# A change to a kernel

A Trainium2 kernel in raw Bass. Each change is traced through the code before it is run; then its result is given, and at the end why.

## The inputs

From the reference program:

~~~python
D_MODEL = 1024
BATCH = 1
SEQ = 128
DEPTH = 2
DEC_BATCH = 1
DEC_SEQ = 256
PAST_LEN = 128
GRID_W = 64
EPS = 1e-6
CONV_CH = 512
CONV_WIDTH = 31
N_Q_HEADS = 8
N_KV_HEADS = 2
Q_PER_KV = N_Q_HEADS // N_KV_HEADS
HEAD_DIM = 128
Q_BLOCK = 128
ROPE_THETA = 10000.0
ATTN_WIDTH = N_Q_HEADS * HEAD_DIM
KV_WIDTH = N_KV_HEADS * HEAD_DIM
IN0_WIDTH = 2 * CONV_CH + ATTN_WIDTH + 2 * KV_WIDTH
OUT0_WIDTH = CONV_CH + ATTN_WIDTH
SPLIT0 = [CONV_CH, 2 * CONV_CH, 2 * CONV_CH + ATTN_WIDTH, 2 * CONV_CH + ATTN_WIDTH + KV_WIDTH]
RET_HEADS = 8
RET_DK = 128
RET_DV = 256
RET_CHUNK = 128
RET_QK_WIDTH = RET_HEADS * RET_DK
RET_V_WIDTH = RET_HEADS * RET_DV
IN1_WIDTH = 2 * RET_QK_WIDTH + 3 * RET_V_WIDTH
SPLIT1 = [RET_QK_WIDTH, 2 * RET_QK_WIDTH, 2 * RET_QK_WIDTH + RET_V_WIDTH, 2 * RET_QK_WIDTH + 2 * RET_V_WIDTH]
N_GROUPS = 4
EXPERTS_PER_GROUP = 4
N_EXPERTS = N_GROUPS * EXPERTS_PER_GROUP
EXPERT_FF = 512
TOP_K = 2
~~~

The reference program's inputs, by name, type and shape:

~~~text
x_prompt: float32 [1, 128, 1024]
x_sample: float32 [1, 256, 1024]
cache_k0: float32 [1, 2, 128, 128]
cache_v0: float32 [1, 2, 128, 128]
state_ret_fwd1: float32 [1, 8, 128, 256]
state_ret_bwd1: float32 [1, 8, 128, 256]
c: float32 [1, 1024]
c_ctx: float32 [1024]
norm_mix_g0: float32 [1024]
mod_w0: float32 [1024, 6144]
mod_b0: float32 [6144]
in_w0: float32 [1024, 2560]
conv_w0: float32 [31, 512]
conv_b0: float32 [512]
conv_norm_g0: float32 [512]
conv_norm_b0: float32 [512]
q_norm_g0: float32 [128]
k_norm_g0: float32 [128]
out_w0: float32 [1536, 1024]
norm_ffn_g0: float32 [1024]
moe_grp_w0: float32 [1024, 4]
moe_grp_b0: float32 [4]
moe_rtr_w0: float32 [4, 1024, 4]
moe_rtr_b0: float32 [4, 4]
moe_w_gate0: float32 [16, 1024, 512]
moe_w_up0: float32 [16, 1024, 512]
moe_w_down0: float32 [16, 512, 1024]
norm_mix_g1: float32 [1024]
mod_w1: float32 [1024, 6144]
mod_b1: float32 [6144]
in_w1: float32 [1024, 8192]
ret_decay_fwd1: float32 [8]
ret_decay_bwd1: float32 [8]
out_w1: float32 [2048, 1024]
norm_ffn_g1: float32 [1024]
moe_grp_w1: float32 [1024, 4]
moe_grp_b1: float32 [4]
moe_rtr_w1: float32 [4, 1024, 4]
moe_rtr_b1: float32 [4, 4]
moe_w_gate1: float32 [16, 1024, 512]
moe_w_up1: float32 [16, 1024, 512]
moe_w_down1: float32 [16, 512, 1024]
final_norm_g: float32 [1024]
~~~

## The kernel

This version passes the check below. Parts that the changes do not touch are left out, as marked.

~~~python
from contextlib import ExitStack
import numpy as np
import concourse.bass as bass
from concourse import mybir
F32 = mybir.dt.float32
I32 = mybir.dt.int32
U32 = mybir.dt.uint32
ALU = mybir.AluOpType
ACT = mybir.ActivationFunctionType
AX = mybir.AxisListType.X
P = 128
D = 1024
KD = D // P
TT = 3
NT = TT * P
# ... lines 16 to 22 stand in the diff
PAD = TAPS // 2
MODW, MODS = 2048, 4
CTX0 = PAD
# ... lines 26 to 29 left out
QH, KH, HD = 8, 2, 128
# ... lines 31 to 33 left out
NG, EG, NE = 4, 4, 16
PAIRS = NE // 2
FF = 512
CAP = 64
OVC = CAP // 2
OVS = (NT - CAP) // OVC
# ... lines 40 to 44 left out
BIG = 1e30
C_ID, C_ONE, C_IOTA, C_UPPER = 0, 128, 256, 320
C_DF, C_DB, C_MF, C_MB = 448, 576, 704, 832
# ... lines 48 to 54 stand in the diff
STEP_CHUNK = {"q": 0, "k": 2, "v": 4, "f": 8, "b": 12}
def plan_retention():
    def jobs(*steps):
        return [("job", s, t) for s in steps for t in range(TT)]
# ... lines 59 to 91 left out
STREAM, PLACE = [], []
# ... lines 93 to 106 left out
def plan_stream():
# ... lines 108 to 111 left out
    use = [("mod", 0, c) for c in range(MODS)] + [("in", 0, 0), ("in", 0, 1)]
# ... lines 113 to 118 left out
    for key in first:
# ... lines 120 to 124 left out
    for kind, step, _ in RET:
        key = ("in", 1, step) if kind == "job" else ("out", 1, step) if kind == "out" else None
        if key and key not in seen:
# ... lines 128 to 147 left out
GLU_BANK = ((6, 1, 2, 3), (0, 4, 5, 7))
SECOND_BANKS = ((5, 6), (3, 4), (7, 5))
BACK = ((0, 0), (1, 0), (0, 1), (2, 0), (1, 1), (2, 1))
# ... lines 151 to 160 stand in the diff
PLAIN = ("q0",)
STEPS1 = [st for kind, st, t in RET if kind == "job" and t == 0 and st not in PLAIN]
PAIR_NO = {st: n for n, st in enumerate(STEPS1)}
# ... lines 164 to 179 left out
def backbone_kernel(nc, x_in, cst, par, fgain, cache_k, cache_v, st_in, mod_w, in_w, out_w, w_gate,
                    w_up, w_down, y_out, new_k, new_v, st_out):
    with ExitStack() as ctx:
        def sb(name, shape, dt=F32):
            return ctx.enter_context(nc.sbuf_tensor(name, shape, dt))[:]
        def sem(name):
            return ctx.enter_context(nc.semaphore(name))
        PS = ctx.enter_context(nc.psum_tensor("PS", [P, 8, 512], F32))
        ring = sb("ring", [P, NRING * SLOT])
        x = sb("x", [P, TT, D])
        hT = sb("hT", [P, KD, NT])
        gate_row = sb("gate_row", [P, 2, D])
        C = sb("C", [P, C_ALL])
        V = sb("V", [P, V_ALL])
# ... lines 194 to 196 left out
        stat = sb("stat", [P, 64])
# ... lines 198 to 200 left out
        brow = sb("brow", [P, PAIRS], I32)
        AREA = LOW + 2 * SLOT
        area = sb("area", [P, AREA])
        ident, ones = C[:, C_ID:C_ID + P], C[:, C_ONE:C_ONE + P]
        eps = C[:, C_EPS:C_EPS + 1]
        iota_cap = C[:, C_IOTA:C_IOTA + CAP]
        iota4 = C[:, C_IOTA4:C_IOTA4 + 4]
# ... lines 208 to 224 left out
        hd = [nc.dram_tensor(f"hd{l}", [NT, D], F32).ap() for l in range(2)]
        yd = nc.dram_tensor("yd", [YROWS + OVS * UROWS, D], F32).ap()
        m = cutter((area, LOW))
        ysb, sgate, rs, key, lg = m(D), m(FF), m(10, TT), m(TT, 16), m(TT, 20)
# ... lines 229 to 236 stand in the diff
        parts = ysb[:, 0:NT].rearrange("p (a b) -> p a b", a=TT)
        diag_f = G.rearrange("p a b -> p (a b)").rearrange("p (c k j) -> p c k j", c=2, k=KD)
        hc = cutter((hT.rearrange("p a b -> p (a b)"), KD * NT))
        gT, gT_ov, y_ov = hc(KD, P), hc(KD, P), hc(D)
        over = y_ov[:, 0:TT * NE * OVS].rearrange("p (a b) -> p a b", b=OVS)
        more = y_ov[:, 512:512 + PAIRS * OVS].rearrange("p (a b) -> p a b", b=OVS)
# ... lines 243 to 286 left out
        par_loaded, x_loaded, cache_loaded = sem("par_loaded"), [sem(f"x_loaded{t}") for t in range(TT)], sem("cache_loaded")
        ring_loaded = [sem(f"ring_loaded{i}") for i in range(NSLOT + 1)]
        cond_ready, mod_mm, mod_copied, mod_col_mm, mod_ready, gain_ready = map(sem, (
            "cond_ready", "mod_mm", "mod_copied", "mod_col_mm", "mod_ready", "gain_ready"))
        sumsq, rms, xn_ready, xnT_mm, hT_dve, hT_act, x_ready = map(sem, (
            "sumsq", "rms", "xn_ready", "xnT_mm", "hT_dve", "hT_act", "x_ready"))
        diag_ready, gate_mm, gate_copied, proj_mm, out_slot, out_mm, out_add = map(sem, (
            "diag_ready", "gate_mm", "gate_copied", "proj_mm", "out_slot", "out_mm", "out_add"))
        sig_done, glu_done, qk_copied, qk_sq, qk_rms, qk_ready, qkT_mm, qkT_copied = map(sem, (
            "sig_done", "glu_done", "qk_copied", "qk_sq", "qk_rms", "qk_ready", "qkT_mm", "qkT_copied"))
        s_mm, s_max, exp_done, pr_ready, prT_mm, prT_copied, o_mm, o_copied, kv_out = map(sem, (
            "s_mm", "s_max", "exp_done", "pr_ready", "prT_mm", "prT_copied", "o_mm", "o_copied", "kv_out"))
        pad_zero, conv_pool, conv_dve, ln_mm, ln_var, ln_std, z_ready, zT_mm, aT_ready = map(sem, (
            "pad_zero", "conv_pool", "conv_dve", "ln_mm", "ln_var", "ln_std", "z_ready", "zT_mm", "aT_ready"))
        router_part, router_copied = sem("router_part"), sem("router_copied")
        router_mm, route_d, route_e, mem_ready, rank_mm, counts_ready, hback_mm, h_copied = map(sem, (
            "router_mm", "route_d", "route_e", "mem_ready", "rank_mm", "counts_ready", "hback_mm", "h_copied"))
        sel_ready, idx_mm, idx_ready, h_stored, gath_mm, gath_copied, egate_mm, eup_mm, silu_done, hid_ready = map(sem, (
            "sel_ready", "idx_mm", "idx_ready", "h_stored", "gath_mm", "gath_copied", "egate_mm", "eup_mm", "silu_done",
            "hid_ready"))
# ... lines 307 to 312 stand in the diff
        yd_filled, combined, selw_ready, selT_mm, selT_copied, y_gated, scat_mm, x_added = map(sem, (
            "yd_filled", "combined", "selw_ready", "selT_mm", "selT_copied", "y_gated", "scat_mm", "x_added"))
        g_loaded = [sem("g_loaded0"), sem("g_loaded1")]
        y1_back, y2_back = ([sem(f"y{i}_back{t}") for t in range(TT)] for i in (1, 2))
        expert_free = [sem("gate_free"), sem("up_free"), sem("down_free")]
        ov_pe, ov_act, ov_dve, ov_key, ov_stored = map(sem, ("ov_pe", "ov_act", "ov_dve", "ov_key", "ov_stored"))
        ov_picks = sem("ov_picks")
        dec_ready, mask_exp, mask_ready, job_copied, rope_done, turn_mm, turn_copied = map(sem, (
            "dec_ready", "mask_exp", "mask_ready", "job_copied", "rope_done", "turn_mm", "turn_copied"))
        kd_ready, rA_mm, smask_ready, st1_ready, rB_mm, yr_ready, yr_sq, yr_rms, mix_ready = map(sem, (
            "kd_ready", "rA_mm", "smask_ready", "st1_ready", "rB_mm", "yr_ready", "yr_sq", "yr_rms", "mix_ready"))
        mixT_mm, mixT_copied, stout_ready, state_out = map(sem, ("mixT_mm", "mixT_copied", "stout_ready", "state_out"))
        st_loaded = [sem("st_loaded0"), sem("st_loaded1")]
        y_ready, y_stored, fg_loaded = sem("y_ready"), sem("y_stored"), sem("fg_loaded")
        dve_chain, pool_chain = sem("dve_chain"), sem("pool_chain")
# ... lines 328 to 335 left out
        def cols(t):
            return slice(t * P, (t + 1) * P)
# ... lines 338 to 341 left out
        def wslot(i):
            kind, _, c = STREAM[i]
            wide = kind == "out" or (kind == "moe" and c % 6 >= 4)
# ... lines 345 to 360 left out
        def _(sp):
# ... lines 362 to 388 left out
            sp.dma_start(V[:, :], par).then_inc(par_loaded, 16)
            sp.dma_start(C[:, :], cst).then_inc(par_loaded, 16)
            for i, (kind, l, c) in enumerate(STREAM):
# ... lines 392 to 405 left out
                else:
                    if c == 0:
                        sp.wait_ge(x_ready, TT * (2 * l + 1))
# ... lines 409 to 423 left out
        def _(pe):
# ... lines 425 to 431 left out
            def modulation(l, chunks):
                for c in chunks:
# ... lines 434 to 438 left out
                    for kk in range(2):
                        for j in range(4):
                            mm = pe.matmul(PS[32 * j:32 * j + 32, mod_bank(g), :], cond[:, 2 * part + kk, :],
                                           wslot(i)[:, kk, j * 512:j * 512 + 512], start=part == 0 and kk == 0,
                                           stop=part == MODS - 1 and kk == 1)
                    mm.then_inc(mod_mm, 1)
                    if part == 0 and c and (l, c) != (0, MODS):
                        columns(l, g - 1)
# ... lines 447 to 468 stand in the diff
                    for half in range(2):
                        pe.matmul(PS[:, banks[2 * c + half], :], ones,
                                  diags[s][:, c, 4 * half:4 * half + 4, :].rearrange("p a b -> p (a b)"),
                                  start=True, stop=True).then_inc(gate_mm, 1)
            def project(lhs, rhs, out, order=range(KD), first=False):
                for n, k in enumerate(order):
                    if first:
                        pe.wait_ge(hT_dve if k < 4 else hT_act, k % 4 + 1)
# ... lines 477 to 488 left out
            for n in range(3 * TT):
# ... lines 490 to 495 left out
                project(lambda k: hT[:, k, cols(n % TT)], lambda k: wslot(i)[:, k, :], PS[:, n % 3, :]).then_inc(proj_mm, 1)
# ... lines 497 to 594 left out
            def experts(l):
                s = 2 * l + 1
                norm_turn(s)
# ... lines 598 to 604 stand in the diff
                for t in range(TT):
# ... lines 606 to 626 stand in the diff
                def here(c):
                    i = INDEX[("moe", l, c)]
                    arrived(pe, i)
# ... lines 630 to 724 left out
                def pair(p):
                    g, direct = base + p, p >= DIRECT
                    a, b, c, _, e = unit_counts(l, p)
# ... lines 728 to 824 left out
            for ev in RET:
# ... lines 826 to 900 left out
                elif kind == "B":
# ... lines 902 to 907 left out
                    for t in range(TT):
                        own, state = ((6, None), (7, 3), (4, 5))[t]
# ... lines 910 to 930 left out
        def _(act):
            def mod_copies(l, chunks):
                for c in chunks:
                    if c % MODS == MODS - 1:
# ... lines 935 to 937 left out
                        act.activation(modrow[:, g % 2, :], PS[:, mod_bank(g), :], ACT.Copy).then_inc(mod_copied, 1)
            def preload(func):
                act.activation(stat[:, 62:63], eps, func)
            def norm_stats(s, t):
                if s and t == 0:
                    preload(ACT.Sqrt)
                if s == 0:
                    act.wait_ge(x_loaded[t], 16)
                else:
                    act.wait_ge(x_ready, TT * (s - 1) + t + 1)
# ... lines 948 to 953 stand in the diff
                act.wait_ge(gain_ready, (1, 2, 3, 3)[s])
                for i in range(4):
                    k = 4 + i
                    a = act.activation(hT[:, k, cols(t)], PS[:, turn_bank(s, t, 1), i * P:(i + 1) * P], ACT.Identity,
                                       bias=modc[:, l, shift + k, cnd(t):cnd(t) + 1], scale=gain[:, s, k, cnd(t):cnd(t) + 1])
                a.then_inc(hT_act, 1)
            def norm(s):
                for t in range(2):
# ... lines 962 to 968 stand in the diff
                b = FIRST_BANKS[1]
                act.wait_ge(xnT_mm, 2 * TT)
                act.wait_ge(gain_ready, 1)
                for i in range(4):
                    k, c = 4 + i, slice(i * P, (i + 1) * P)
                    act.activation(hT[:, k, 0:P], PS[:, b[0], c], ACT.Identity, bias=modc[:, 0, k, 0:1],
                                   scale=gain[:, 0, k, 0:1])
                    act.activation(hT[:, k, P:NT].rearrange("p (a b) -> p a b", a=2), PS[:, b[1]:b[2] + 1, c],
                                   ACT.Identity, bias=modc[:, 0, k, 1:2], scale=gain[:, 0, k, 1:2]).then_inc(hT_act, 1)
            def gate_copies(s, banks, rows=range(4)):
                for i in rows:
                    act.wait_ge(gate_mm, 4 * s + i + 1)
                    act.activation(gate_row[:, i // 2, (i % 2) * 512:(i % 2) * 512 + 512],
                                   PS[:, banks[i % len(banks)], :], ACT.Copy).then_inc(gate_copied, 1)
# ... lines 983 to 996 left out
            for b in range(CB):
                act.wait_ge(proj_mm, JOBS[(0, 1, b)])
                act.activation(sig[:, b, :], PS[:, GLU_BANK[1][b], 0:NT], ACT.Sigmoid).then_inc(sig_done, 1)
            for n in range(3 * TT):
# ... lines 1001 to 1006 left out
                for i in range(len(heads)):
                    a = act.activation(squares[:, i * HD:(i + 1) * HD], PS[:, n % 3, i * HD:(i + 1) * HD], ACT.Square,
                                       accum_out=stat[:, r + 8 + i:r + 9 + i])
# ... lines 1010 to 1013 left out
                act.activation(stat[:, r:r + len(heads)], stat[:, r + 8:r + 8 + len(heads)], ACT.Sqrt, bias=eps,
                               scale=1.0 / HD).then_inc(qk_rms, 1)
                act.wait_ge(qk_inv, n + 1)
                for i, hd in enumerate(heads):
                    a = act.activation(qk[:, t, hd, :], PS[:, n % 3, i * HD:(i + 1) * HD], ACT.Copy,
                                       scale=stat[:, r + i:r + i + 1])
# ... lines 1020 to 1042 left out
            for u in range(TT * QH + 3):
                if u < TT * QH:
# ... lines 1045 to 1047 left out
                    act.activation(pr[:, u % 3, 0:n], PS[:, 3 + u % 2, 0:n], ACT.Exp, bias=stat[:, 46 + u % 2:47 + u % 2],
                                   scale=HD ** -0.5, accum_out=stat[:, 48 + u % 2:49 + u % 2]).then_inc(exp_done, 1)
                    if u % 3 == 0:
                        mod_copies(1, [MODS + u // 3])
                if 2 <= u < TT * QH + 2:
# ... lines 1053 to 1055 left out
                    act.activation(prT[:, w % 2, 0:n], PS[:, 5 + w % 2, 0:n], ACT.Copy).then_inc(prT_copied, 1)
                if u >= 3 and (u - 3) % 4 == 3:
                    g = (u - 3) // 4
                    act.wait_ge(o_mm, g + 1)
                    act.activation(oT[:, 4 * (g % 2):4 * (g % 2) + 4, cols(g // 2)],
                                   PS[:, 7, :].rearrange("p (a b) -> p a b", a=4),
                                   ACT.Copy).then_inc(o_copied, 1)
            for t in range(TT):
                act.wait_ge(ln_var, t + 1)
                act.activation(stat[:, 58 + t % 2:59 + t % 2], stat[:, 57:58], ACT.Sqrt, bias=eps).then_inc(ln_std, 1)
            for t in range(TT):
                act.wait_ge(zT_mm, t + 1)
                for b in range(CB):
                    a = act.activation(aT[:, b, cols(t)], PS[:, (7, 6, 7)[t], b * P:(b + 1) * P], ACT.Silu,
                                       bias=V[:, V_CNB + b:V_CNB + b + 1], scale=V[:, V_CNG + b:V_CNG + b + 1])
                a.then_inc(aT_ready, 1)
            def experts(l):
# ... lines 1073 to 1082 stand in the diff
                act.wait_ge(route_d, 2 * l + 2)
                act.activation(rs[:, 6, :], rs[:, 5, :], ACT.Exp).then_inc(route_e, 1)
                base = PAIRS * l
                def copy2(dst, bank):
                    for half in range(2):
                        a = act.activation(dst[:, half * 512:half * 512 + 512], PS[:, bank + half, :], ACT.Copy)
                    return a
                def gathered(p):
                    for half in range(2):
                        act.wait_ge(gath_mm, 2 * (base + p) + half + 1)
                        act.activation(gT[:, 4 * half:4 * half + 4, :].rearrange("p a b -> p (a b)"), PS[:, 2 + half, :],
                                       ACT.Copy).then_inc(gath_copied, 1)
                def store(src, at, landed):
                    act.dma_start(yd[bass.ds(at, P), :], src).then_inc(landed, 16)
                def unit(p, a, b, at, stored, n, bound):
                    act.wait_ge(ov_pe, a + 1)
                    act.activation(gT_few.rearrange("p a b -> p (a b)"), PS[:, 2, :], ACT.Copy).then_inc(ov_act, 1)
# ... lines 1100 to 1109 left out
                    act.activation(hidT[:, 0:2, :].rearrange("p a b -> p (a b)"), PS[:, 4, 0:HALF], ACT.Copy).then_inc(ov_act, 1)
                    if p < DIRECT:
                        act.wait_ge(ov_pe, a + 5)
                        act.wait_ge(ov_stored, stored)
                        act.activation(y_ov[:, 0:512], PS[:, 5, :], ACT.Copy).then_inc(ov_act, 1)
# ... lines 1115 to 1121 left out
                def scale_back(t):
                    act.wait_ge(y1_back[t], 16 * (l + 1))
                    act.activation(y1[l][t], y1[l][t], ACT.Identity, scale=there[:, 0, t:t + 1]).then_inc(y1_scaled, 1)
                def pair(p):
                    g, direct = base + p, p >= DIRECT
                    a, b, c, o, _ = unit_counts(l, p)
# ... lines 1128 to 1141 left out
                    if direct:
                        act.wait_ge(selT_mm, d + 1)
                        act.activation(selT.rearrange("p a b -> p (a b)"), PS[:, 7, 0:NT], ACT.Copy).then_inc(selT_copied, 1)
                    act.wait_ge(hidT_mm, g + 1)
                    act.activation(hidT.rearrange("p a b -> p (a b)"), PS[:, 4, :], ACT.Copy).then_inc(hidT_copied, 1)
# ... lines 1147 to 1151 left out
                    else:
                        need(act, pair_stored, 16 * (DIRECT * l + p))
                        for half in range(2):
                            act.wait_ge(down_mm, 2 * g + half + 1)
                            act.activation(ysb[:, half * 512:half * 512 + 512], PS[:, 5 + half, :],
                                           ACT.Copy).then_inc(y_copied, 1)
# ... lines 1158 to 1222 left out
            for d in range(2):
                for h0, pc in ((0, (0, 1)[d]), (1, (2, 3)[d])):
                    act.activation(dec[:, h0, d * RH:(d + 1) * RH], lgam[:, d * RH:(d + 1) * RH], ACT.Exp,
                                   scale=C[:, C_POS + pc:C_POS + pc + 1])
# ... lines 1227 to 1233 left out
            for ev in RET:
# ... lines 1235 to 1275 left out
                elif kind == "B":
# ... lines 1277 to 1279 left out
                    for t in range(TT):
                        for d in range(2):
                            out = (spare if a == RH - 1 else mix, smask_v)[d][:, t, :]
                            i = act.activation(out, yr[:, t, d, :], ACT.Square,
                                               accum_out=stat[:, 16 + 2 * t + d:17 + 2 * t + d])
# ... lines 1285 to 1308 left out
        def _(pool):
# ... lines 1310 to 1366 left out
        def _(dve):
# ... lines 1368 to 1372 left out
            def link(ins):
                dve.wait_ge(dve_chain, mark(ins))
            def mod_columns(l, n, a, b, sites):
# ... lines 1376 to 1383 left out
                for s in sites:
                    scale = KD * (1 + 3 * (s % 2))
# ... lines 1386 to 1391 left out
            def scaled(s, t):
                dve.wait_ge(rms, TT * s + t + 1)
                link(dve.reciprocal(stat[:, 8 + t:9 + t], stat[:, 4 + t:5 + t]))
                if s == 4 and t == 0:
                    dve.wait_ge(fg_loaded, 16)
                if s < 4:
                    dve.tensor_scalar(xn[:, t, :], x[:, t, :], stat[:, 8 + t:9 + t], None, ALU.mult).then_inc(xn_ready, 1)
                else:
                    dve.scalar_tensor_tensor(h[:, t, :], x[:, t, :], stat[:, 8 + t:9 + t], fg, ALU.mult,
                                             ALU.mult).then_inc(y_ready, 1)
            def norm(s, ahead=0):
                l, shift = s // 2, 24 * (s % 2)
                def evac(t):
                    dve.wait_ge(xnT_mm, 2 * (TT * s + t) + 1)
                    for k in range(4):
                        i = dve.tensor_scalar(hT[:, k, cols(t)], PS[:, turn_bank(s, t, 0), k * P:(k + 1) * P],
                                              gain[:, s, k, cnd(t):cnd(t) + 1], modc[:, l, shift + k, cnd(t):cnd(t) + 1],
                                              ALU.mult, ALU.add)
                    i.then_inc(hT_dve, 1)
                for t in range(ahead, 2):
                    scaled(s, t)
                evac(0)
                scaled(s, 2)
                evac(1)
                evac(2)
# ... lines 1417 to 1477 left out
            for b in range(CB):
                dve.wait_ge(sig_done, b + 1)
                dve.wait_ge(proj_mm, JOBS[(0, 0, b)])
                val = PS[:, GLU_BANK[0][b], 0:NT]
# ... lines 1482 to 1486 left out
            for n in range(3 * TT):
# ... lines 1488 to 1494 left out
                dve.reciprocal(r, r).then_inc(qk_inv, 1)
# ... lines 1496 to 1526 left out
            for t in range(TT):
                dve.wait_ge(ln_mm, t + 1)
                link(dve.bn_stats(stat[:, 16:22], PS[:, 6 + t % 2, :]))
                dve.bn_aggr(stat[:, 56:58], stat[:, 16:22]).then_inc(ln_var, 1)
                dve.wait_ge(ln_std, t + 1)
                link(dve.reciprocal(stat[:, 60:61], stat[:, 58 + t % 2:59 + t % 2]))
                dve.tensor_scalar(z[:, t, :], PS[:, 6 + t % 2, :], stat[:, 56:57], stat[:, 60:61],
                                  ALU.subtract, ALU.mult).then_inc(z_ready, 1)
            dve.wait_ge(gate_copied, 4)
            for i in range(6):
# ... lines 1537 to 1539 left out
                o = (0, 1, 2, 3, 4, 2)[i] * 512
                part = tm[:, o:o + 512]
                link(dve.tensor_tensor(part, PS[:, i, :], gate_row[:, cnd(t), s], ALU.mult))
# ... lines 1543 to 1593 stand in the diff
                    places = iota_cap.unsqueeze(1).unsqueeze(1).to_broadcast([P, TT, 2, CAP])
                    return dve.tensor_tensor(dst.rearrange("p t (e c) -> p t e c", e=2), keys, places, ALU.is_equal)
                def weighted(p, pick):
                    o = 2 * (p - DIRECT)
                    pick = pick.rearrange("p t (e c) -> p t e c", e=2)
                    return dve.tensor_tensor(pick, pick, wl[:, :, o:o + 2].unsqueeze(3).to_broadcast([P, TT, 2, CAP]), ALU.mult)
# ... lines 1600 to 1606 left out
                def more_picks(p, count, step):
                    keys = key[:, :, 2 * p:2 * p + 2]
                    dve.tensor_scalar(keys, keys, -float(step), None, ALU.add).then_inc(ov_key, 1)
                    dve.wait_ge(ov_key, count)
                    dve.tensor_tensor(sel_ov[:, :, 0:UROWS].rearrange("p t (e c) -> p t e c", e=2),
                                      keys.unsqueeze(3).to_broadcast([P, TT, 2, OVC]),
                                      iota_cap[:, 0:OVC].unsqueeze(1).unsqueeze(1).to_broadcast([P, TT, 2, OVC]),
                                      ALU.is_equal).then_inc(ov_picks, 1)
                def token_rows(p):
                    dve.wait_ge(idx_mm, 2 * l + p - DIRECT + 1)
                    dve.tensor_copy(idx[:, p:p + 1], PS[:, 7, p:p + 1]).then_inc(idx_ready, 1)
                picks(0, sel).then_inc(sel_ready, 1)
# ... lines 1619 to 1624 stand in the diff
                                       steps.unsqueeze(1).to_broadcast([P, PAIRS, OVS]), ALU.is_gt))
                link(dve.tensor_reduce(pre, more, AX, ALU.add))
                link(dve.tensor_tensor(tri, pre.unsqueeze(1).to_broadcast([P, PAIRS, PAIRS]),
                                       C[:, C_TRI:C_TRI + PAIRS * PAIRS].rearrange("p (a b) -> p a b", a=PAIRS), ALU.mult))
                link(dve.tensor_reduce(pre, tri, AX, ALU.add))
# ... lines 1630 to 1644 stand in the diff
                                           ALU.mult))
                    link(dve.tensor_reduce(there[:, c, :], em[:, :, 0:kept], AX, ALU.add))
                    link(dve.tensor_tensor(there[:, c, :], there[:, c, :], rs[:, 8 + c, :], ALU.mult))
                    link(dve.tensor_tensor(wl2 if c else wl, em[:, :, kept:NE],
                                           rs[:, 8 + c, :].unsqueeze(2).to_broadcast([P, TT, 4]), ALU.mult))
# ... lines 1650 to 1669 left out
                def pair(p):
                    g, direct, last = base + p, p >= DIRECT, p == PAIRS - 1
                    a, b, c, _, e = unit_counts(l, p)
# ... lines 1673 to 1698 left out
                    if p == DIRECT:
                        dve.wait_ge(gate_copied, 4 * s + 4)
                        dve.wait_ge(pair_stored, 16 * DIRECT * (l + 1))
                        dve.wait_ge(ov_stored, 32 * OVS * DIRECT * (l + 1) + 16)
# ... lines 1703 to 1788 left out
            dve.tensor_tensor(hsum[:, 2], hsum[:, 0], a11, ALU.subtract).then_inc(hsum_ready, 1)
            dve.wait_ge(hsum_ready, 3)
            dve.tensor_tensor(hsum[:, 3], a12, hsum[:, 2], ALU.subtract).then_inc(hsum_ready, 1)
# ... lines 1792 to 1795 left out
            def roped(ev):
                _, a, b = ev
                src = (qtok if a[0] == "q" else ktok)[:, b, :].rearrange("p (a b) -> p a b", a=4)
                need(dve, rope_done, ROPE_NO[ev] - 1)
                rope(rtmp[:, 0, :].rearrange("p (a b) -> p a b", a=4), rtmp[:, 1, :].rearrange("p (a b) -> p a b", a=4),
                     src, 4, C[:, C_COS + P * (b - 1):C_COS + P * b],
                     C[:, C_SIN + P * (b - 1):C_SIN + P * b]).then_inc(rope_done, 1)
            def pair_sums(a, b):
                m = PAIR_NO[a]
                if b == 0:
# ... lines 1806 to 1810 left out
                    low, high = w[:, 0:4, :], w[:, 4:8, :]
                    for j, (u, v) in enumerate(((low[:, :, HALF:], low[:, :, 0:HALF]), (high[:, :, HALF:], low[:, :, HALF:]),
# ... lines 1813 to 1815 left out
                        dve.tensor_tensor(term[:, j], u, v, ALU.subtract).then_inc(term_ready, 1)
# ... lines 1817 to 1837 left out
            ahead = {0: ("job", "f1", 1), 1: ("job", "b1", 2), 2: ("job", "v2", 1), 3: ("job", "b2", 1), 4: ("A", 5, 0),
# ... lines 1839 to 1843 left out
            for ev in order:
# ... lines 1845 to 1854 left out
                elif kind == "out":
# ... lines 1856 to 1865 left out
                    if a == 3 and half:
                        i.then_inc(x_ready, 1)
                        dve.wait_ge(x_ready, 6 + t + 1)
# ... lines 1869 to 1874 stand in the diff
                    dve.wait_ge(rA_mm, 3 * a + 1)
                    dve.wait_ge(mask_ready, a + 1)
                    need(dve, yr_sq, a)
                    for d in range(2):
                        i = dve.tensor_tensor(smask[:, d, :, :], PS[:, 3, 0:NT].rearrange("p (a b) -> p a b", a=TT),
# ... lines 1880 to 1887 left out
                elif kind == "B":
                    need(dve, mix_ready, a)
                    for t in range(TT):
                        own, state = ((6, None), (7, 3), (4, 5))[t]
                        dve.wait_ge(rB_mm, TT * a + t + 1)
                        if t == 0:
                            dve.tensor_copy(yr[:, 0].rearrange("p a b -> p (a b)"), PS[:, own, :]).then_inc(yr_ready, 1)
# ... lines 1895 to 1900 left out
                        dve.tensor_tensor(yr[:, t].rearrange("p a b -> p (a b)"), yr[:, t].rearrange("p a b -> p (a b)"),
                                          PS[:, own, :], ALU.add).then_inc(yr_ready, 1)
# ... lines 1903 to 1915 left out
            for t in range(TT):
                scaled(4, t)
def shape_constants():
    c = np.zeros((P, C_ALL), np.float32)
# ... lines 1920 to 1926 stand in the diff
    c[:, C_MF:C_MF + P] = i[None, :] >= i[:, None]
    c[:, C_MB:C_MB + P] = i[:, None] >= i[None, :]
    tok = np.arange(2 * P)
    pos = np.stack([tok // 64, tok % 64]).astype(np.float32)
    freqs = (np.float32(10000.0) ** (-np.arange(32, dtype=np.float32) / np.float32(32))).astype(np.float32)
# ... lines 1932 to 1943 left out
    c[:, C_IOTA4:C_IOTA4 + 4] = np.arange(4)
    c[:, C_POS] = i + 1
    c[:, C_POS + 1] = P - i
    c[:, C_POS + 2] = P - 1 - i
    c[:, C_POS + 3] = i
# ... lines 1949 to 1955 stand in the diff
    c[:, C_TRI:C_TRI + PAIRS * PAIRS] = np.tril(np.ones((PAIRS, PAIRS)), -1).reshape(-1)
    return c
def kernel(**inputs):
# ... lines 1959 to 1982 left out
        return nc.dram_tensor(name, shape, _mybir.dt.from_np(_np.dtype("float32")), kind="ExternalOutput").ap()
# ... lines 1984 to 2002 left out
~~~

## The check

Each version is built for the chip and then run in the instruction-level simulator with its race detector on. The run must end, and the outputs must be finite and agree with the reference within bounds. A version can fail by a data race, a semaphore race, a deadlock, NaN or inf, wrong values, a read of memory that it has not written, or a refusal by the build. The simulator fills memory that was never written with NaN and refuses most reads of bytes that still belong to an earlier tile.

## Change 1, to the kernel above

~~~diff
--- before.py
+++ after.py
@@ -16,7 +16,7 @@
 SLOT = 4096
 NRING = 6
 NSLOT = 8
-LOW = 9100
+LOW = 9064
 CONV = 512
 CB = CONV // P
 TAPS = 31
@@ -48,7 +48,8 @@
 C_COS, C_SIN = 960, 1216
 C_SEL8, C_IOTA4, C_POS, C_EPS, C_SEL20 = 1472, 1480, 1484, 1488, 1490
 C_TOK, C_E64, C_STEP, C_LAND, C_TRI = 1510, 1513, 1529, 1539, 1559
-C_ALL = 1623
+C_DESC, C_EARLIER = 1623, 1627
+C_ALL = 1643
 V_MODB, V_NG, V_CB, V_CNG, V_CNB, V_CW, V_COND = 0, 96, 128, 132, 136, 140, 264
 V_RW, V_RB, V_DEC, V_QKG = 280, 600, 640, 656
 V_ALL = 912
@@ -151,10 +152,14 @@
 BACK_BANK = ((2, 3, 4, 7, 5, 6), (2, 3, 4, 7, 0, 1))
 FEW_BACK = ((1, 2), (2, 6), (0, 4))
 STEPS = ((5, 4, 1), (9, 4, 5))
+NORM_BANKS = {1: (6, 0, 2), 3: (6, 4, 2)}
+BACK_TO_H = {1: (4, 6, 0), 3: (0, 4, 6)}
 def turn_bank(s, t, half):
+    if s in NORM_BANKS:
+        return NORM_BANKS[s][t] + half
     if s == 0:
         return FIRST_BANKS[half][t]
-    return SECOND_BANKS[t][half] if s == 2 else 4 + 2 * (t % 2) + half
+    return SECOND_BANKS[t][half]
 def unit_counts(l, p):
     n, d = OVS * (PAIRS * l + p), OVS * (2 * l + max(p - DIRECT, 0))
     return [n * STEPS[0][i] + d * (STEPS[1][i] - STEPS[0][i]) for i in range(3)] + [n - d, (OVS + 1) * (PAIRS * l + p)]
@@ -229,8 +234,9 @@
         m(1776 - D - FF - 10 * TT - 36 * TT)
         h, G, hid, hidT = m(TT, D), m(2, D), m(FF), m(4, P)
         sel, sel_ov = m(TT, P), m(TT, P)
-        gd, ge, cd, oh, es, es2, o1, o2, ed = (m(TT, 4) for _ in range(9))
-        em, mem, ke = m(TT, 16), m(TT, 16), m(TT, 16)
+        gd, ge, cd, oh, es, o1, o2 = (m(TT, 4) for _ in range(7))
+        em, mem7, ke = m(TT, 16), m(2 * TT + 1, 16), m(TT, 16)
+        mem = mem7[:, TT:2 * TT, :]
         row, cntf, pre, brows = m(2, TT), m(PAIRS), m(PAIRS), m(NE)
         wl, wl2, there = m(TT, 4), m(TT, 4), m(2, TT)
         xn = h
@@ -307,6 +313,7 @@
         hidT_mm, hidT_copied, down_mm, y_copied, pair_stored, rows_ready, y1_scaled = map(sem, (
             "hidT_mm", "hidT_copied", "down_mm", "y_copied", "pair_stored", "rows_ready", "y1_scaled"))
         early_ready = sem("early_ready")
+        half_ready, half_sq = sem("half_ready"), sem("half_sq")
         qk_inv = sem("qk_inv")
         hsum_ready, term_ready, prod_mm, sums_done = map(sem, ("hsum_ready", "term_ready", "prod_mm", "sums_done"))
         prod_copied = sem("prod_copied")
@@ -447,22 +454,28 @@
                 if (l, chunks[-1]) in ((1, 11), (0, MODS - 1)):
                     columns(l, g)
             def norm_turn(s):
-                if s == 1:
-                    pe.wait_ge(x_ready, TT)
                 for t in range(TT):
                     turn_tile(s, t)
                 if s:
+                    pe.wait_ge(hT_dve, TT * s + 2)
+                    pe.wait_ge(hT_act, TT * s + 2)
+                    back_to_h(s, 0)
                     pe.wait_ge(hT_dve, TT * s + 4)
                     pe.wait_ge(hT_act, TT * s + 4)
             def turn_tile(s, t):
                 pe.wait_ge(xn_ready, TT * s + t + 1)
                 for half in range(2):
-                    if t == 2 and s:
-                        pe.wait_ge(hT_act if half and s != 2 else hT_dve, TT * s + 2)
+                    if t == 2 and s == 2:
+                        pe.wait_ge(hT_dve, TT * s + 2)
                     for i in range(4):
                         k = 4 * half + i
                         mm = pe.transpose(PS[:, turn_bank(s, t, half), i * P:(i + 1) * P], xn[:, t, k * P:(k + 1) * P], ident)
                     mm.then_inc(xnT_mm, 1)
+            def back_to_h(s, t):
+                for half in range(2):
+                    for i in range(4):
+                        mm = pe.transpose(PS[:, BACK_TO_H[s][t] + half, i * P:(i + 1) * P], hT[:, 4 * half + i, cols(t)], ident)
+                    mm.then_inc(hback_mm, 1)
             def gate_rows(s, banks, chunks=range(2)):
                 for c in chunks:
                     pe.wait_ge(diag_ready, 2 * s + c + 1)
@@ -598,7 +611,7 @@
                 for kk in range(2):
                     for j in range(4):
                         o = V_RW + 160 * l + 20 * (4 * kk + j)
-                        mm = pe.matmul(PS[32 * j:32 * j + 32, 1, 0:NT], V[:, o:o + 32], hT[:, 4 * kk + j, :],
+                        mm = pe.matmul(PS[32 * j:32 * j + 32, 3, 0:NT], V[:, o:o + 32], hT[:, 4 * kk + j, :],
                                        start=kk == 0, stop=kk == 1)
                 mm.then_inc(router_part, 1)
                 pe.wait_ge(router_copied, l + 1)
@@ -606,21 +619,12 @@
                     mm = pe.matmul(PS[:, 2, 20 * t:20 * t + 20], parts[:, t, :], C[:, C_SEL20:C_SEL20 + 20],
                                    start=True, stop=True)
                 mm.then_inc(router_mm, 1)
-                for t in range(TT):
-                    for half in range(2):
-                        if t == 2:
-                            pe.wait_ge(h_copied, 6 * l + half + 1)
-                        for i in range(4):
-                            mm = pe.transpose(PS[:, 4 + 2 * (t % 2) + half, i * P:(i + 1) * P],
-                                              hT[:, 4 * half + i, cols(t)], ident)
-                        mm.then_inc(hback_mm, 1)
+                back_to_h(s, 1)
+                back_to_h(s, 2)
                 pe.wait_ge(mem_ready, l + 1)
-                for t in range(TT):
-                    for v in range(t + 1):
-                        mm = pe.matmul(PS[:, 3, 16 * t:16 * t + 16], C[:, C_UPPER:C_UPPER + P] if v == t else ones,
-                                       mem[:, v, :], start=v == 0, stop=v == t)
-                for v in range(TT):
-                    mm = pe.matmul(PS[:, 3, 48:64], ones, mem[:, v, :], start=v == 0, stop=v == TT - 1)
+                for v in range(TT + 1):
+                    mm = pe.matmul(PS[:, 3, 0:64], ones if v else C[:, C_UPPER:C_UPPER + P],
+                                   mem7[:, TT - v:TT - v + 4, :].rearrange("p a b -> p (a b)"), start=v == 0, stop=v == TT)
                 mm.then_inc(rank_mm, 1)
                 pe.wait_ge(h_copied, 6 * l + 6)
                 base = PAIRS * l
@@ -948,6 +952,17 @@
                 act.activation(xn[:, t, :], x[:, t, :], ACT.Square, accum_out=stat[:, t:t + 1]).then_inc(sumsq, 1)
                 act.wait_ge(sumsq, TT * s + t + 1)
                 act.activation(stat[:, 4 + t:5 + t], stat[:, t:t + 1], ACT.Sqrt, bias=eps, scale=1.0 / D).then_inc(rms, 1)
+            def last_stats(s):
+                l = s // 2
+                act.wait_ge(half_ready, l + 1)
+                act.activation(xn[:, 2, 0:512], x[:, 2, 0:512], ACT.Square, accum_out=stat[:, 12:13]).then_inc(half_sq, 1)
+                act.wait_ge(half_sq, 2 * l + 1)
+                act.activation(stat[:, 13:14], stat[:, 12:13], ACT.Identity, bias=eps, scale=1.0 / D).then_inc(half_sq, 1)
+                act.wait_ge(x_ready, TT * s)
+                act.activation(xn[:, 2, 512:D], x[:, 2, 512:D], ACT.Square, accum_out=stat[:, 2:3]).then_inc(sumsq, 1)
+                act.wait_ge(half_sq, 2 * l + 2)
+                act.wait_ge(sumsq, TT * s + 3)
+                act.activation(stat[:, 6:7], stat[:, 2:3], ACT.Sqrt, bias=stat[:, 13:14], scale=1.0 / D).then_inc(rms, 1)
             def norm_evac(s, t):
                 l, shift = s // 2, 24 * (s % 2)
                 act.wait_ge(xnT_mm, 2 * (TT * s + t) + 2)
@@ -962,7 +977,10 @@
                     norm_stats(s, t)
                 if s == 2:
                     norm_evac(s, 0)
-                norm_stats(s, 2)
+                if s % 2:
+                    last_stats(s)
+                else:
+                    norm_stats(s, 2)
                 for t in range(s == 2, TT):
                     norm_evac(s, t)
             def first_evac():
@@ -1073,10 +1091,10 @@
                 s = 2 * l + 1
                 norm(s)
                 act.wait_ge(router_part, l + 1)
-                act.activation(parts.rearrange("p a b -> p (a b)"), PS[:, 1, 0:NT], ACT.Copy).then_inc(router_copied, 1)
+                act.activation(parts.rearrange("p a b -> p (a b)"), PS[:, 3, 0:NT], ACT.Copy).then_inc(router_copied, 1)
                 for i in range(6):
                     act.wait_ge(hback_mm, 6 * l + i + 1)
-                    act.activation(h[:, i // 2, (i % 2) * 512:(i % 2) * 512 + 512], PS[:, 4 + i % 4, :],
+                    act.activation(h[:, i // 2, (i % 2) * 512:(i % 2) * 512 + 512], PS[:, BACK_TO_H[s][i // 2] + i % 2, :],
                                    ACT.Copy).then_inc(h_copied, 1)
                 act.wait_ge(route_d, 2 * l + 1)
                 act.activation(ge, gd, ACT.Exp).then_inc(route_e, 1)
@@ -1543,51 +1561,48 @@
                 i = dve.tensor_tensor(x[:, t, s], x[:, t, s], part, ALU.add)
                 if half:
                     i.then_inc(x_ready, 1)
+                elif t == 2:
+                    i.then_inc(half_ready, 1)
                 else:
                     mark(i)
+                if t and not half:
+                    scaled(1, t - 1)
             def experts(l):
                 s = 2 * l + 1
-                norm(s, l)
+                norm(s, 2)
+                dve.memset(mem7[:, 0:TT, :], 0.0)
+                dve.memset(mem7[:, 2 * TT:, :], 0.0)
                 t4, t44 = [P, TT, 4], [P, TT, 4, 4]
-                row4 = iota4.unsqueeze(1).to_broadcast(t4)
                 def wide(i):
                     return rs[:, i, :].unsqueeze(2).to_broadcast(t4)
-                def first_max(val, low, hot):
-                    link(dve.tensor_scalar(cd, val, 0.0, 8.0, ALU.is_lt, ALU.mult))
-                    link(dve.tensor_tensor(cd, cd, row4, ALU.add))
-                    link(dve.tensor_reduce(rs[:, low, :], cd, AX, ALU.min))
-                    link(dve.tensor_tensor(hot, row4, wide(low), ALU.is_equal))
                 dve.wait_ge(router_mm, l + 1)
                 link(dve.tensor_tensor(lg, PS[:, 2, 0:60].rearrange("p (a b) -> p a b", a=TT),
                                        V[:, V_RB + 20 * l:V_RB + 20 * l + 20].unsqueeze(1).to_broadcast([P, TT, 20]), ALU.add))
                 link(dve.tensor_reduce(rs[:, 0, :], lg[:, :, 0:4], AX, ALU.max))
                 dve.tensor_tensor(gd, lg[:, :, 0:4], wide(0), ALU.subtract).then_inc(route_d, 1)
                 dve.wait_ge(route_d, 2 * l + 1)
-                first_max(gd, 1, oh)
+                desc = C[:, C_DESC:C_DESC + 4].unsqueeze(1).to_broadcast(t4)
+                earlier = C[:, C_EARLIER:C_EARLIER + 16].rearrange("p (e j) -> p e j", e=4).unsqueeze(1).to_broadcast(t44)
+                link(dve.scalar_tensor_tensor(cd, gd, 0.0, desc, ALU.is_equal, ALU.mult))
+                link(dve.tensor_reduce(rs[:, 1, :], cd, AX, ALU.max))
+                link(dve.tensor_tensor(oh, cd, wide(1), ALU.is_equal))
                 em4 = em.rearrange("p t (g e) -> p t g e", g=NG)
                 link(dve.tensor_tensor(em4, lg[:, :, 4:20].rearrange("p t (g e) -> p t g e", g=NG),
                                        oh.unsqueeze(3).to_broadcast(t44), ALU.mult))
                 link(dve.tensor_reduce(es, em.rearrange("p t (g e) -> p t e g", g=NG), AX, ALU.add))
-                link(dve.tensor_reduce(rs[:, 2, :], es, AX, ALU.max))
-                link(dve.tensor_tensor(ed, es, wide(2), ALU.subtract))
-                first_max(ed, 3, o1)
-                link(dve.scalar_tensor_tensor(es2, o1, -BIG, es, ALU.mult, ALU.add))
-                link(dve.tensor_reduce(rs[:, 4, :], es2, AX, ALU.max))
-                dve.tensor_tensor(rs[:, 5, :], rs[:, 4, :], rs[:, 2, :], ALU.subtract).then_inc(route_d, 1)
-                link(dve.tensor_tensor(ed, es2, wide(4), ALU.subtract))
-                first_max(ed, 3, o2)
-                link(dve.tensor_tensor(cd, o1, o2, ALU.add))
+                other, own = es.unsqueeze(2).to_broadcast(t44), es.unsqueeze(3).to_broadcast(t44)
+                ahead = ke.rearrange("p t (e j) -> p t e j", e=4)
+                dve.tensor_tensor(em4, other, own, ALU.is_gt)
+                link(dve.tensor_tensor(ahead, other, own, ALU.is_equal))
+                link(dve.tensor_tensor(ahead, ahead, earlier, ALU.mult))
+                link(dve.tensor_tensor(ahead, ahead, em4, ALU.add))
+                link(dve.tensor_reduce(cd, ahead, AX, ALU.add))
+                link(dve.tensor_scalar(o1, cd, 2.0, None, ALU.is_lt))
                 dve.tensor_tensor(mem.rearrange("p t (g e) -> p t g e", g=NG), oh.unsqueeze(3).to_broadcast(t44),
-                                  cd.unsqueeze(2).to_broadcast(t44), ALU.mult).then_inc(mem_ready, 1)
-                dve.wait_ge(route_e, 2 * l + 2)
-                link(dve.tensor_reduce(rs[:, 7, :], ge, AX, ALU.add))
-                link(dve.scalar_tensor_tensor(rs[:, 8, :], rs[:, 6, :], 1.0, rs[:, 7, :], ALU.add, ALU.mult))
-                link(dve.reciprocal(rs[:, 8, :], rs[:, 8, :]))
-                link(dve.tensor_tensor(rs[:, 9, :], rs[:, 6, :], rs[:, 8, :], ALU.mult))
+                                  o1.unsqueeze(2).to_broadcast(t44), ALU.mult).then_inc(mem_ready, 1)
                 dve.wait_ge(rank_mm, l + 1)
                 link(dve.scalar_tensor_tensor(key, PS[:, 3, 0:48].rearrange("p (a b) -> p a b", a=TT), 1.0, mem,
                                               ALU.add, ALU.mult))
-                link(dve.tensor_scalar(key, key, -1.0, None, ALU.add))
                 base = PAIRS * l
                 def picks(p, dst):
                     keys = key[:, :, 2 * p:2 * p + 2].unsqueeze(3).to_broadcast([P, TT, 2, CAP])
@@ -1619,6 +1634,11 @@
                 link(dve.tensor_reduce(cntf, PS[:, 3, 48:64].rearrange("p (a b) -> p a b", b=2), AX, ALU.max))
                 dve.tensor_copy(counts, cntf).then_inc(counts_ready, 1)
                 dve.wait_ge(counts_ready, l + 1)
+                for i, hot in enumerate((o1, o2)):
+                    link(dve.tensor_scalar(hot, cd, float(i), None, ALU.is_equal))
+                    link(dve.tensor_tensor(em[:, :, 4 * i:4 * i + 4], es, hot, ALU.mult))
+                    link(dve.tensor_reduce(rs[:, 2 + i, :], em[:, :, 4 * i:4 * i + 4], AX, ALU.add))
+                dve.tensor_tensor(rs[:, 5, :], rs[:, 3, :], rs[:, 2, :], ALU.subtract).then_inc(route_d, 1)
                 steps = C[:, C_STEP:C_STEP + OVS]
                 key48 = key.rearrange("p a b -> p (a b)")
                 link(dve.tensor_tensor(more, cntf.unsqueeze(2).to_broadcast([P, PAIRS, OVS]),
@@ -1630,15 +1650,20 @@
                 link(dve.scalar_tensor_tensor(brows.rearrange("p (a b) -> p a b", b=2),
                                               pre.unsqueeze(2).to_broadcast([P, PAIRS, 2]), float(UROWS),
                                               C[:, C_E64:C_E64 + NE].rearrange("p (a b) -> p a b", b=2), ALU.mult, ALU.add))
-                dve.tensor_copy(brow, brows.rearrange("p (a b) -> p a b", b=2)[:, :, 0])
+                dve.tensor_scalar(brow, brows.rearrange("p (a b) -> p a b", b=2)[:, :, 0], 1.0, None, ALU.add)
                 link(dve.tensor_tensor(over, key48.unsqueeze(2).to_broadcast([P, TT * NE, OVS]),
-                                       steps.unsqueeze(1).to_broadcast([P, TT * NE, OVS]), ALU.is_ge))
+                                       steps.unsqueeze(1).to_broadcast([P, TT * NE, OVS]), ALU.is_gt))
                 land = C[:, C_LAND:C_LAND + 2 * OVS].rearrange("p (e u) -> p e u", e=2)
                 over2 = over.rearrange("p (a e) u -> p a e u", e=2)
                 link(dve.tensor_tensor(over2, over2, land.unsqueeze(1).to_broadcast([P, TT * PAIRS, 2, OVS]), ALU.mult))
                 link(dve.tensor_reduce(ke.rearrange("p a b -> p (a b)"), over, AX, ALU.add))
                 link(dve.tensor_tensor(ke, ke, key, ALU.add))
                 link(dve.tensor_tensor(ke, ke, brows.unsqueeze(1).to_broadcast([P, TT, NE]), ALU.add))
+                dve.wait_ge(route_e, 2 * l + 2)
+                link(dve.tensor_reduce(rs[:, 7, :], ge, AX, ALU.add))
+                link(dve.scalar_tensor_tensor(rs[:, 8, :], rs[:, 6, :], 1.0, rs[:, 7, :], ALU.add, ALU.mult))
+                link(dve.reciprocal(rs[:, 8, :], rs[:, 8, :]))
+                link(dve.tensor_tensor(rs[:, 9, :], rs[:, 6, :], rs[:, 8, :], ALU.mult))
                 kept = 2 * DIRECT
                 for c, hot in ((0, o1), (1, o2)):
                     link(dve.tensor_tensor(em4, oh.unsqueeze(3).to_broadcast(t44), hot.unsqueeze(2).to_broadcast(t44),
@@ -1869,6 +1894,10 @@
                         if t == 1:
                             dve.wait_ge(state_out, 32 * RH)
                             scaled(3, 0)
+                    elif a == 3 and t == 2:
+                        i.then_inc(half_ready, 1)
+                        dve.wait_ge(half_ready, 2)
+                        scaled(3, 1)
                     else:
                         link(i)
                 elif kind == "A":
@@ -1920,7 +1949,7 @@
     i = np.arange(P)
     c[:, C_ID:C_ID + P] = np.eye(P)
     c[:, C_ONE:C_ONE + P] = 1
-    c[:, C_IOTA:C_IOTA + CAP] = np.arange(CAP)
+    c[:, C_IOTA:C_IOTA + CAP] = np.arange(1, CAP + 1)
     c[:, C_UPPER:C_UPPER + P] = i[:, None] < i[None, :]
     c[:, C_DF:C_DF + P] = np.maximum(i[None, :] - i[:, None], 0)
     c[:, C_DB:C_DB + P] = np.maximum(i[:, None] - i[None, :], 0)
@@ -1949,7 +1978,9 @@
     c[:, C_EPS] = EPS
     for t in range(TT):
         c[:, C_TOK + t] = t * P + i
-    c[:, C_E64:C_E64 + NE] = np.arange(NE) * CAP
+    c[:, C_E64:C_E64 + NE] = np.arange(NE) * CAP - 1
+    c[:, C_DESC:C_DESC + 4] = np.arange(4, 0, -1)
+    c[:, C_EARLIER:C_EARLIER + 16] = np.tril(np.ones((4, 4)), -1).reshape(-1)
     c[:, C_STEP:C_STEP + OVS] = CAP + np.arange(OVS) * OVC
     c[:, C_LAND:C_LAND + 2 * OVS] = OVC
     c[:, C_LAND] = CAP
~~~

### Trace

1. Hunks in order.
- LOW falls from 9100 to 9064 floats; C grows by 20 columns (C_DESC, C_EARLIER).
- NORM_BANKS and BACK_TO_H give the norm transposes and back-transposes new PSUM banks.
- The cutter drops es2 and ed; mem becomes blocks 3..5 of a seven-block mem7.
- Semaphores half_ready and half_sq are new.
- PE: norm_turn loses the x_ready wait and gains back_to_h(s, 0); router parts move from bank 1 to bank 3; ranks become four matmuls.
- ACT: last_stats splits tile 2's sum of squares; parts and h copies read the new banks.
- DVE: scaled(1, ..) moves into the out loop, scaled(3, 1) into the retention out; routing is rewritten; keys become 1-based.
- Constants: iota becomes 1..64, E64 loses 1, DESC and EARLIER are filled.

2. Space. The cutter first reaches 1776. h 3072, G 2048, hid 512 and hidT 512 give 7920. sel and sel_ov give 8688, seven 12s give 8772, em 48 + mem7 112 + ke 48 give 8980, the 38 of row to brows gives 9018, and wl, wl2, there give 9048. That is within 9064 with 16 to spare. Per partition the SBUF change is +80 bytes for C and -144 for area, so the total shrinks. Other carvings of area are left out. C_EARLIER ends at 1643 = C_ALL.

3. Could DVE deadlock in the first out loop? `if t and not half: scaled(1, t-1)` waits `rms` at 4, and ACT needs `x_ready` 1 first. The lines mapping i to (t, half) are left out. With t = i//2, i=1 raises x_ready to 1, and i=2 (t=1, half 0) may wait on rms 4. i=3 raises x_ready to 2; i=4 raises half_ready and then waits on rms 5, which needs x_ready 2. i=5 raises x_ready to 3. No cycle. An order such as BACK's would block at i=1, but BACK stands beside BACK_BANK and FEW_BACK, which suggests the experts' return; no printed line puts it here.

4. last_stats. For l=0 half_ready is 1 after tile 2's first half. Square goes to stat 12 with half_sq 1; Identity puts ss/D + eps in stat 13 with half_sq 2; then x_ready 3 and the second Square into stat 2, sumsq 6. The Sqrt waits for half_sq 2 and sumsq 6 and computes sqrt(ss2/D + stat 13), the full mean plus eps. For l=1 the values are half_ready 2, half_sq 3 and 4, x_ready 9, sumsq 12. All are reached. rms still gets one increment per tile.

5. Does xn[:, 2, 0:512] still hold someone's data when ACT writes it early? It is h's third tile, floats 3824..4335 of area. At i=5 DVE still writes `tm` slot 2 and PE may still read its out operands. The placements of tm, aT, oT and mixT are left out, so no overlap is shown. The earlier code already wrote xn tiles 0 and 1 during this loop, which says nothing about tile 2.

6. PE banks at s=1. Turn 0 writes 6,7, turn 1 writes 0,1, turn 2 writes 2,3. Out uses banks 0..5 by `PS[:, i, :]`. Turn 1 needs xn_ready 5, from scaled(1, 1) after i=4, so banks 0..3 are read. Turn 2 follows scaled(1, 2), after i=5. back_to_h(1, 0) writes 4,5 after hT_dve 5; evac(0) stands behind i=5's linked read, so both are free. back_to_h(1, 1) takes 6,7 and (1, 2) takes 0,1 after hT counts 7, when every evac is done. The Trainium skill's PSUM page has two engines collide on one bank and quadrant; here each reuse has a semaphore before it. Other earlier users of 6,7 (zT, ln) are behind aT_ready and the out matmuls.

7. At s=3: turns in 6,4,2; back in 0,4,6. Back 0 waits hT_dve and hT_act 11, which DVE reaches after all its out adds. Back 1 and 2 follow counts 13. Turn 0 in 6,7 may run while DVE still adds tile 2; the retention out banks are left out, so this stays open without a shown fault.

8. Does norm_turn(2) meet `BACK_TO_H[s]` with key 2? It would raise an error at build. The printed caller is experts with s = 2*l+1, so 1 and 3. s=2 is served in turn_tile by its own `s == 2` branch; its caller is left out. The separate turn_tile suits direct calls. Not shown as a fault.

9. Router. Parts land in bank 3 after hT counts 7, so ACT's read of turn 2's half there is over. Rank writes bank 3 after router_copied. Logits use bank 2, whose DVE evac is finished.

10. Rank matmuls. v=0 uses blocks 3..6 with UPPER: U·m0, U·m1, U·m2, 0. v=1 uses 2..5 with ones: 0, m0, m1, m2. v=2 uses 1..4: 0, 0, m0, m1. v=3 uses 0..3: 0, 0, 0, m0. Columns 32..47 get U·m2+m1+m0 and 48..63 get all three. Correct. One group over the same 64 columns: first start clears, the rest accumulate, as the skill's PSUM page states. Zero blocks: two memsets cover 0..2 and 6, `2 * TT:` being index 6 only. They precede many linked DVE instructions, and mem_ready is raised later on that FIFO engine.

11. Routing. cd = (gd==0)·(4,3,2,1); its max picks the first maximum, and equality gives one hot. The em4 entry [e,j] is es[j] > es[e]; ties count only j<e through tril(-1). cd is then the rank 0..3, and cd<2 picks two. em4 is unlinked, but two linked instructions separate it from its reader. o1 and o2 become cd==0 and cd==1; rs 3 - rs 2 is second minus first. gd is untouched while ACT takes its exponent.

12. Waits after moving route_d 2l+2. It now follows rank_mm and counts_ready. PE's rank needs mem_ready only; ACT's h copies need hback, which PE issues before rank. ACT reaches route_e 2l+2 and DVE waits for it before rs 6 and ge are read. No cycle.

13. The shift. key = (rank+1)·mem, 0 for nonmembers; iota 1..64 never matches 0. Overflow key 65 less 64 is 1 and matches the first place. `is_gt` 64 replaces `is_ge` 64 on a key one higher. brows is one lower, so ke is unchanged; brow adds 1 back. more tests counts, which did not move.

14. The retention tail. At a=3, t=2, half 0, half_ready becomes 2 and DVE waits on it, replacing the link; scaled(3, 1) needs rms 11 from x_ready 8, raised at tile 1. norm(3, 2) then skips both. xn_ready stays in order.

15. Forecast: no printed line shows a fault. The riskiest new access is ACT's early write of xn tile 2, whose source is closed by `act.wait_ge(half_ready, l + 1)` but whose old tenant is in left-out lines. A pass is the likelier result, a data race next.

Verdict before the run: it passes the check (chance of passing: 73 in 100).

### Result

The version passed the check. It also gave the right result on a Trainium2 chip.

## Why change 1 passed

A near version failed with a data race:

~~~text
PsumBankConflict: PSUM bank conflict (core 0): PE WRITE(PS) and the earlier DVE READ(PS) both use PSUM bank 4, partitions 0-31, and nothing orders them: the earlier instruction is DVE instruction #897 and engine PE is only synchronized with DVE instructions through #893.
[cut]
~~~

From that version to this one (the hunks that bear on the fault; one other is left out):

~~~diff
--- before.py
+++ after.py
@@ -154,5 +154,5 @@
 STEPS = ((5, 4, 1), (9, 4, 5))
 NORM_BANKS = {1: (6, 0, 2), 3: (6, 4, 2)}
-BACK_TO_H = (4, 6, 0)
+BACK_TO_H = {1: (4, 6, 0), 3: (0, 4, 6)}
 def turn_bank(s, t, half):
     if s in NORM_BANKS:
@@ -460,5 +460,5 @@
                     pe.wait_ge(hT_dve, TT * s + 2)
                     pe.wait_ge(hT_act, TT * s + 2)
-                    back_to_h(0)
+                    back_to_h(s, 0)
                     pe.wait_ge(hT_dve, TT * s + 4)
                     pe.wait_ge(hT_act, TT * s + 4)
@@ -472,8 +472,8 @@
                         mm = pe.transpose(PS[:, turn_bank(s, t, half), i * P:(i + 1) * P], xn[:, t, k * P:(k + 1) * P], ident)
                     mm.then_inc(xnT_mm, 1)
-            def back_to_h(t):
+            def back_to_h(s, t):
                 for half in range(2):
                     for i in range(4):
-                        mm = pe.transpose(PS[:, BACK_TO_H[t] + half, i * P:(i + 1) * P], hT[:, 4 * half + i, cols(t)], ident)
+                        mm = pe.transpose(PS[:, BACK_TO_H[s][t] + half, i * P:(i + 1) * P], hT[:, 4 * half + i, cols(t)], ident)
                     mm.then_inc(hback_mm, 1)
             def gate_rows(s, banks, chunks=range(2)):
@@ -612,5 +612,5 @@
                     for j in range(4):
                         o = V_RW + 160 * l + 20 * (4 * kk + j)
-                        mm = pe.matmul(PS[32 * j:32 * j + 32, 1, 0:NT], V[:, o:o + 32], hT[:, 4 * kk + j, :],
+                        mm = pe.matmul(PS[32 * j:32 * j + 32, 3, 0:NT], V[:, o:o + 32], hT[:, 4 * kk + j, :],
                                        start=kk == 0, stop=kk == 1)
                 mm.then_inc(router_part, 1)
@@ -1092,8 +1092,8 @@
                 norm(s)
                 act.wait_ge(router_part, l + 1)
-                act.activation(parts.rearrange("p a b -> p (a b)"), PS[:, 1, 0:NT], ACT.Copy).then_inc(router_copied, 1)
+                act.activation(parts.rearrange("p a b -> p (a b)"), PS[:, 3, 0:NT], ACT.Copy).then_inc(router_copied, 1)
                 for i in range(6):
                     act.wait_ge(hback_mm, 6 * l + i + 1)
-                    act.activation(h[:, i // 2, (i % 2) * 512:(i % 2) * 512 + 512], PS[:, BACK_TO_H[i // 2] + i % 2, :],
+                    act.activation(h[:, i // 2, (i % 2) * 512:(i % 2) * 512 + 512], PS[:, BACK_TO_H[s][i // 2] + i % 2, :],
                                    ACT.Copy).then_inc(h_copied, 1)
                 act.wait_ge(route_d, 2 * l + 1)
~~~

The tightest place is `back_to_h(s, 0)`. It runs after `pe.wait_ge(hT_dve, TT * s + 2)`, before the second and third evacuations are known to be done. The first norm advances `hT_dve` by 4, later ones by 3, so 11 at s=3 means only `evac(0)`. Turn 1 at s=3 lies in banks 4 and 5 (`3: (6, 4, 2)`), which `evac(1)` and ACT's `norm_evac` may still read.

`BACK_TO_H = {1: (4, 6, 0), 3: (0, 4, 6)}` keeps it right: tile 0 goes to banks 0 and 1, and banks 4 and 5 are reused only after the counts reach 13. At s=1 turn 1 is in 0 and 1, so 4 and 5 are free.

The near version used `(4, 6, 0)` for both layers. Its message names PE writing bank 4 against DVE read #897, with PE synchronized only through #893. Likely #893 is tile 2's `scaled`, awaited by turn 2 through `xn_ready`, and #897 belongs to `evac(1)` at s=3; the message names neither. The rule, from the message and the PSUM page: accesses by two engines to one bank and quadrant must be ordered.

Since tile 0's back-transpose now fills bank 1, the router parts moved to bank 3, already evacuated at 13.

The trace in hindsight. Steps 6, 7 and 9 carried the verdict by tracing the new bank tables and waits. Step 7 gives the right counts, "hT_dve and hT_act 11" and 13, but checks 11 only against out adds: at 11 DVE's `evac(1)` may still read bank 4 and ACT's `norm_evac` bank 5, and safety comes from tile 0 using 0 and 1. That pair was not named, so the real risk was closed only in part. Steps 3, 5, 7 and 8 rested on left-out lines (loop mapping, old tenants of xn tile 2, retention banks, the s=2 caller); the passing run settles them for the simulator, and the chip run showed the right result.

To carry over. When a transpose is moved ahead of the remaining evacuations, work out which evacuations the awaited count includes in each layer, and check its PSUM banks against those still to be read.
